# A change to a kernel

A Trainium2 kernel in Tile. Each change is traced through the code before it is run; then its result is given, and at the end why.

## The inputs

From the reference program:

~~~python
D_MODEL = 1024
BATCH = 1
SEQ = 512
DEPTH = 4
N_MIXERS = 3
N_MLA_LAYERS = (DEPTH + 2) // 3
N_DIL_LAYERS = (DEPTH + 1) // 3
N_RWKV_LAYERS = DEPTH // 3
MLA_HEADS = 16
MLA_Q_LORA = 384
MLA_KV_LORA = 256
MLA_NOPE = 64
MLA_ROPE = 32
MLA_V = 64
ROPE_THETA = 10000.0
Q_BLOCK = 128
DIL_GROUPS = ((128, 1), (512, 4), (2048, 16))
DIL_HEADS = 16
DIL_HEAD_DIM = 64
DIL_BLOCK = 128
RWKV_HEAD = 64
RWKV_HEADS = D_MODEL // RWKV_HEAD
RWKV_DECAY_LORA = 64
RWKV_A_LORA = 64
RWKV_GATE_LORA = 160
RWKV_GN_EPS = 64e-5
D_FF = 2752
CONV_WIDTH = 3
ALPHA = (2 * DEPTH) ** 0.25
BETA = (8 * DEPTH) ** -0.25
LN_EPS = 1e-5
RMS_EPS = 1e-6
NEG_INF = -1e30
kernel_name = "hybrid_mla_dilated_rwkv7_convffn_deepnorm"
~~~

The reference program's inputs, by name, type and shape:

~~~text
x: float32 [1, 512, 1024]
positions: int32 [1, 512]
ln_g: float32 [4, 2, 1024]
ln_b: float32 [4, 2, 1024]
mla_w_down: float32 [2, 1024, 672]
mla_q_norm: float32 [2, 384]
mla_kv_norm: float32 [2, 256]
mla_w_uq: float32 [2, 384, 1536]
mla_w_ukv: float32 [2, 256, 2048]
mla_w_o: float32 [2, 1024, 1024]
dil_w_qkv: float32 [1, 1024, 9216]
dil_w_o: float32 [1, 1024, 1024]
rwkv_mu: float32 [1, 6, 1024]
rwkv_w_rkv: float32 [1, 3, 1024, 1024]
rwkv_w0: float32 [1, 1024]
rwkv_w1: float32 [1, 1024, 64]
rwkv_w2: float32 [1, 64, 1024]
rwkv_a0: float32 [1, 1024]
rwkv_a1: float32 [1, 1024, 64]
rwkv_a2: float32 [1, 64, 1024]
rwkv_g1: float32 [1, 1024, 160]
rwkv_g2: float32 [1, 160, 1024]
rwkv_k_k: float32 [1, 1024]
rwkv_k_a: float32 [1, 1024]
rwkv_r_k: float32 [1, 16, 64]
rwkv_ln_w: float32 [1, 1024]
rwkv_ln_b: float32 [1, 1024]
rwkv_w_o: float32 [1, 1024, 1024]
ffn_w_in: float32 [4, 1024, 5504]
ffn_conv_w: float32 [4, 3, 2752]
ffn_conv_b: float32 [4, 2752]
ffn_w_out: float32 [4, 2752, 1024]
~~~

## The kernel

This version passes the check below. Parts that the changes do not touch are left out, as marked.

~~~python
import math
from contextlib import ExitStack
import concourse.bass as bass
import concourse.tile as tile
from concourse import mybir
from concourse._compat import with_exitstack
F32 = mybir.dt.float32
F32R = mybir.dt.float32r
BF16 = mybir.dt.bfloat16
I32 = mybir.dt.int32
AF = mybir.ActivationFunctionType
OP = mybir.AluOpType
PSUM = bass.MemoryType.PSUM
D = 1024
S = 512
DEPTH = 4
KD = D // 128
NT = S // 128
# ... lines 19 to 25 left out
HALVES = (slice(0, S // 2), slice(S // 2, S))
# ... lines 27 to 34 left out
class Chunk:
    def __init__(self, loads, pieces, view):
        self.loads, self.pieces, self.view, self.place = loads, pieces, view, None
# ... lines 38 to 43 left out
def block(w, k0, nk, cols):
# ... lines 45 to 60 left out
    pieces = []
    if full:
        pieces.append((lambda t: view(t)[:, :full, :],) * 2)
    if full < nk:
        pieces.append((lambda t: view(t)[:64, full, :],) * 2 + (lambda t: view(t)[64:, full, :],))
    return Chunk(loads, pieces, view)
# ... lines 67 to 70 left out
class Stream:
    def __init__(self, nc, pool, ahead_load=6, ahead_split=2, raw_bufs=4, bufs=3):
        self.nc, self.pool = nc, pool
        self.al, self.asp, self.rb, self.sb = ahead_load, ahead_split, raw_bufs, bufs
# ... lines 75 to 86 left out
    def _split(self, i, engine=None):
# ... lines 88 to 91 left out
            hi = self.pool.tile([128, WMAX], F32R, tag="whi", name="whi", bufs=self.sb)
            lo = self.pool.tile([128, WMAX], F32R, tag="wlo", name="wlo", bufs=self.sb)
        for dst, src, *low in c.pieces:
# ... lines 95 to 130 left out
        self.net, self.ids, self.n = net, ids, 0
# ... lines 132 to 134 left out
        return self.net.ps.tile(list(shape), F32, tag=f"b{i}", name=f"b{i}")
# ... lines 136 to 140 left out
class Net:
    def __init__(self, ctx, tc, ins, out):
# ... lines 143 to 145 left out
        self.wpool = ctx.enter_context(tc.tile_pool(name="wts", bufs=1))
        self.ps = ctx.enter_context(tc.tile_pool(name="ps", bufs=1, space=PSUM))
# ... lines 148 to 153 left out
        self.xh = [self.act.tile([128, S], F32R, tag=f"xh{i}", name=f"xh{i}") for i in range(KD)]
        self.xl = [self.act.tile([128, S], F32R, tag=f"xl{i}", name=f"xl{i}") for i in range(KD)]
# ... lines 156 to 199 left out
    def start(self):
        nc, tc, ins = self.nc, self.tc, self.ins
        kinds = {k for k, _, _ in SUBLAYERS}
        ps = Banks(self, range(8))
        with tc.tile_pool(name="in_sb", bufs=1) as sb:
# ... lines 205 to 224 left out
            for sub in self.subs:
                if isinstance(sub, RWKV):
                    sub.load()
# ... lines 228 to 232 left out
            for k in range(KD):
                nc.scalar.activation(self.xh[k], p[k], AF.Copy)
                nc.vector.tensor_copy(self.x[k], p[k])
                (nc.gpsimd if k % 3 else nc.vector).tensor_tensor(self.xl[k], self.x[k], self.xh[k].bitcast(F32), op=OP.subtract)
# ... lines 237 to 239 left out
    def rope_tables(self, sb):
# ... lines 241 to 254 left out
        for i, f in enumerate(ROPE_FREQ):
# ... lines 256 to 267 left out
        def sine():
# ... lines 269 to 279 left out
            nc.scalar.activation(rope, a, AF.Sin, scale=sc[:, 2:3])
            nc.sync.dma_start(self.rope, rope)
        return sine
    def mm3(self, out, wh, wl, xh, xl, first, last, skip=None):
        nc = self.nc
        skip = {"skip_group_check": True} if skip else {}
        nc.tensor.matmul(out, wh, xh, start=first, stop=False, **skip)
        nc.tensor.matmul(out, wh, xl, start=False, stop=False, **skip)
        nc.tensor.matmul(out, wl, xh, start=False, stop=last, **skip)
# ... lines 289 to 296 left out
    def panel(self, acc, w, ks, rhs, cols=None, final=KD - 1, first=0, skip=False):
        cols = cols or slice(0, S)
        wh, wl = w
        for m, a in enumerate(acc):
            cs = slice(m * 128, (m + 1) * 128)
            for j, kk in enumerate(ks, first):
                xh, xl, r = rhs(kk)
                if r == 64:
                    self.nc.tensor.matmul(a[:, cols], wh[:, j, cs], xh[:, cols], start=False, stop=False)
                    self.nc.tensor.matmul(a[:, cols], wh[:, j, cs], xl[:, cols], start=False, stop=True)
                else:
                    self.mm3(a[:, cols], wh[:, j, cs], wl[:, j, cs], xh[:, cols], xl[:, cols], kk == 0, kk == final, skip)
    def rhs(self, kk):
        return self.xh[kk], self.xl[kk], 128
    def scratch(self, tag):
        return self.act.tile([128, S], F32, tag=tag, name="scr_" + tag)
    def align(self, pool, name="align"):
        pool.tile([128, 96], F32, name=name)
    def renew(self, k):
        self.xh[k], self.xl[k] = (self.act.tile([128, S], F32R, tag=f"{n}{k}", name=f"{n}{k}") for n in ("xh", "xl"))
    def head(self, acc, more):
        pool = self.nc.gpsimd if self.pending else None
        w = [self.w.get()] + [self.w.get(True, pool) for _ in range(2 if self.pending else 1)]
        parts = HALVES if self.pending else (slice(0, S),)
        for n, cols in enumerate(parts):
            for kk in range(4 * len(w)):
                a, k = (acc, kk) if kk < KD else (more, kk - KD)
                ws = [[t[:, kk % 4, m * 128:(m + 1) * 128] for t in w[kk // 4]] for m in range(2)]
                xh, xl = self.xh[k][:, cols], self.xl[k][:, cols]
                start = k == 0 and (n == 0 or a is acc)
                for p, (wh, wl) in zip(a, ws):
                    self.nc.tensor.matmul(p[:, cols], wh, xh, start=start, stop=False, skip_group_check=True)
                    self.nc.tensor.matmul(p[:, cols], wl, xh, start=False, stop=False, skip_group_check=True)
                for p, (wh, wl) in zip(a, ws):
                    self.nc.tensor.matmul(p[:, cols], wh, xl, start=False, stop=k == KD - 1, skip_group_check=True)
                if n == 0 and kk in (2, 5, 7):
                    self.settle(1)
                if n == len(parts) - 1 and kk % 4 == 3:
                    self.w.drop()
        self.headed = parts if len(w) > 2 else ()
    def rest(self, more):
# ... lines 338 to 355 left out
    def project(self, i):
        self.ln_begin()
        for p in range(3):
# ... lines 359 to 366 left out
            for m, a in enumerate(acc):
# ... lines 368 to 375 left out
    def tail(self, part, add, rest, i, w):
        n = rest[-1][0] + 1
# ... lines 378 to 383 left out
        for k, _ in enumerate(self.ln_stats(0)):
            if k == 3 and n == 2:
                run(add(1, 0))
        for j, ks in rest[:-1]:
            part(1, j, ks)
        if self.last:
# ... lines 390 to 392 left out
            part(1, *rest[-1])
# ... lines 394 to 396 left out
            stats = self.ln_stats(1)
            next(stats)
            next(out)
            run(first)
            run(stats)
            run(out)
            return
        parts = self.parts
        apply = self.ln_apply(0, i, w, parts)
        if n > 2:
            next(apply)
            part(1, *rest[-1])
        else:
            part(1, *rest[-1])
# ... lines 411 to 416 left out
        stats = self.ln_stats(1)
        if self.mixing:
            self.mixing = [seq(f, lambda: run(stats, 2)) for f in self.mixing]
        run(apply)
        if self.next:
            run(stats)
        def end_stats():
            run(stats)
        def first():
            self.apply = self.ln_apply(1, i, w, parts)
# ... lines 427 to 431 left out
        self.pending, self.norm = [end_stats, first, second], (i, w, parts)
# ... lines 433 to 448 left out
    def ln_center(self):
# ... lines 450 to 452 left out
        nc.scalar.activation(self.c, p, AF.Copy, scale=float(KD // half))
# ... lines 454 to 459 left out
    def ln_sum(self, j, cols=slice(0, S)):
        nc, x, s1, s2 = self.nc, self.x[j][:, cols], self.s1[:, cols], self.s2[:, cols]
        if j == 0:
            nc.scalar.activation(s2, x, AF.Square)
            return
        q = self.lnpool.tile([128, S], F32, tag="q", name="q", bufs=2)[:, cols]
        nc.scalar.activation(q, x, AF.Square)
# ... lines 467 to 494 left out
    def ln_stats(self, h):
# ... lines 496 to 502 left out
        var, rstd, nmr = (sm[:, j * n:(j + 1) * n] for j in range(3))
# ... lines 504 to 506 left out
        nc.vector.scalar_tensor_tensor(var, mu, -1.0, mu, op0=OP.mult, op1=OP.mult)
        yield
        nc.vector.scalar_tensor_tensor(var, st[:, n:2 * n], LN_EPS, var, op0=OP.add, op1=OP.add)
        yield
        yield from self.rsqrt_steps(self.lnpool, var, rstd, n)
        nc.vector.tensor_tensor(nmr, mu, rstd, op=OP.mult)
        self.lnv[h] = rstd, nmr
    def ln_apply(self, h, i, w, parts):
# ... lines 515 to 517 left out
        for j, c in enumerate(self.lnv[h]):
# ... lines 519 to 522 left out
        for p in range(0, KD, 2):
# ... lines 524 to 526 left out
            hs = [self.xh[k][:, cols] for k in ks]
            gs = [dict(scale=self.lnp[:, gb + k:gb + k + 1], bias=self.lnp[:, 64 + gb + k:64 + gb + k + 1]) for k in ks]
# ... lines 529 to 531 left out
            for j, k in enumerate(ks):
                if parts:
                    nc.scalar.activation(hs[j], xs[j], AF.Identity, **gs[j])
                nc.scalar.activation(xs[j], xs[j], AF.Identity, **gs[j])
                if parts:
                    nc.gpsimd.tensor_tensor(self.xl[k][:, cols], xs[j], hs[j].bitcast(F32), op=OP.subtract)
# ... lines 538 to 540 left out
    def rows(self, i, w):
        r = {}
        for n, v in (("xh", "ln_g"), ("xl", "ln_b")):
            for j in range(2):
                t = r[v, j] = self.scratch(f"{n}{j}")
                self.nc.sync.dma_start(t, self.ins[v][i, w:w + 1, j * S:(j + 1) * S].to_broadcast([128, S]))
        return r
    def output(self, h):
# ... lines 549 to 561 left out
        o = [self.scratch(("xh", "xl")[h] + str(2 + m)) for m in range(4)]
        for (t, j), o_ in zip(places, o):
            c = t - h * n
            nc.scalar.activation(o_, banks[t, j], AF.Identity, scale=rstd[:, c:c + 1], bias=nmr[:, c:c + 1])
        yield
        for m, ((t, j), o) in enumerate(zip(places, o)):
# ... lines 568 to 570 left out
    def finish(self):
        if self.last:
# ... lines 573 to 588 left out
class FFN:
    KF = 22
    def __init__(self, net, idx, i):
        self.net, self.i = net, i
# ... lines 593 to 605 left out
        c.pieces = [(lambda b, k=k: b[:, k, :], lambda t, k=k: src(t)[:, k, :]) for k in range(5)]
        c.pieces.append((lambda b: b[:64, 5, :], lambda t: src(t)[:64, 5, :], lambda b: b[64:, 5, :]))
# ... lines 608 to 611 left out
    def emit(self):
        net, nc, tc = self.net, self.net.nc, self.net.tc
        with ExitStack() as st:
# ... lines 615 to 622 left out
            for p in range(self.KF):
# ... lines 624 to 631 left out
                elif p == 1:
                    net.rest(more)
# ... lines 634 to 642 left out
                nc.scalar.activation(t[:r], pa[:r], AF.Identity, scale=c[2], bias=c[3])
# ... lines 644 to 655 left out
            for p in range(3):
# ... lines 657 to 661 left out
                for m, a in enumerate(acc):
# ... lines 663 to 675 left out
class MLA:
    DRAIN = "bbqbbqbbbqbqbb"
    def __init__(self, net, idx, i):
        self.net, self.idx, self.i = net, idx, i
# ... lines 680 to 692 left out
    def pe_chunk(wd, kc):
# ... lines 694 to 697 left out
        pieces = [(lambda t, a=a, n=n: view(t)[:, :, a:a + n], lambda t, b=b, n=n: raw(t)[:, :, b:b + n])
# ... lines 699 to 703 left out
        return Chunk(loads, pieces, view)
# ... lines 705 to 713 left out
    def qk_chunk(wq, wkv, p):
# ... lines 715 to 722 left out
        sq = wq.rearrange("(k p) (h c) -> p k h c", p=128, c=96)
        sk = wkv.rearrange("(k p) (h c) -> p k h c", p=128, c=128)
        loads = [(lambda t: rq(t).rearrange("p k h c -> p k (h c)"),
                  sq[:, :, 2 * p:2 * p + 2, :].rearrange("p k h c -> p k (h c)"))]
        loads += [(lambda t, k=k: rk(t)[:, k], sk[:, k, 2 * p:2 * p + 2, :64]) for k in range(2)]
        pieces = [(lambda t: vq(t)[:, :, :, :96], rq),
# ... lines 729 to 731 left out
        return Chunk(loads, pieces, lambda t: (vq(t), vk(t)))
    def emit(self):
        net, nc, tc = self.net, self.net.nc, self.net.tc
# ... lines 735 to 740 left out
    def latents(self, sb):
        net, nc = self.net, self.net.nc
# ... lines 743 to 755 left out
        def keep(m, p):
            g = m // 3
            first = g not in rms
            q = sb.tile([128, S], F32, tag="sq" if first else "sqt", name="sq", bufs=2)
            nc.scalar.activation(q, p, AF.Square)
# ... lines 761 to 771 left out
        def stats(g):
            p = R.next()
            for t in range(NT):
                nc.tensor.matmul(p[:, t:t + 1], rms[g][:, t * 128:(t + 1) * 128], net.ones_d[:, 0:1],
                                 start=True, stop=True)
            sm = sb.tile([128, 2 * NT], F32, tag="rms_sm", name="rms_sm", bufs=2)
            nc.vector.tensor_scalar(sm[:, :NT], p[:, :NT], float(D) / (MLA_KV_LORA if g else MLA_Q_LORA), RMS_EPS,
                                    op0=OP.mult, op1=OP.add)
            net.rsqrt(sb, sm[:, :NT], sm[:, NT:], NT)
            rms[g] = sm[:, NT:]
        def norm(g):
# ... lines 783 to 786 left out
            for n, m in enumerate(ms):
# ... lines 788 to 806 left out
        net.rest(b)
        stats(1)
# ... lines 809 to 818 left out
        stats(0)
# ... lines 820 to 823 left out
    def heads(self, sb, ch, cl, kpe, v):
        net, nc = self.net, self.net.nc
# ... lines 826 to 831 left out
        wts = {}
        def project(h):
# ... lines 834 to 854 left out
            hi, lo = q[h] = [sb.tile([128, S], F32R, tag=n, name="q", bufs=2) for n in ("sq", "sqt")]
# ... lines 856 to 858 left out
        def scores(h):
# ... lines 860 to 879 left out
            for t in range(NT):
                nc.scalar.activation(ev[t], sv[t], AF.Exp, scale=MLA_SCALE, bias=sm[:, 4 + t:5 + t],
                                     accum_out=sm[:, 8 + t:9 + t])
# ... lines 883 to 906 left out
        def output(h):
# ... lines 908 to 915 left out
            net.split(o[0], net.xh[h // 2], net.xl[h // 2])
# ... lines 917 to 932 left out
class Dilated:
    HEADS = 16
    SCALE = 64.0 ** -0.5
# ... lines 936 to 938 left out
        self.net, self.i = net, i
# ... lines 940 to 955 left out
        net, nc, tc = self.net, self.net.nc, self.net.tc
# ... lines 957 to 972 left out
    def drain(self):
        net = self.net
        def split(p):
            net.nc.scalar.activation(net.xh[p], self.o[p], AF.Copy)
            (net.nc.gpsimd if p < self.LATE else net.nc.vector).tensor_tensor(net.xl[p], self.o[p], net.xh[p].bitcast(F32), op=OP.subtract)
# ... lines 978 to 993 left out
    def queries_keys(self, p):
        net, sb = self.net, self.sb
        for g in range(3):
# ... lines 997 to 1000 left out
            elif p == 0 and g == 1:
                net.rest(acc)
# ... lines 1003 to 1014 left out
    def values(self, n):
        net, nc, sb = self.net, self.net.nc, self.sb
        for g in range(3):
            acc = [self.G.next() for _ in range(2)]
            for kc in range(2):
                wh, wl = net.w.get()
                for t in range(NT):
                    out = acc[t // 2][:, (t % 2) * 256:(t % 2) * 256 + 256]
                    for k in range(4):
                        kk = kc * 4 + k
                        ts = slice(t * 128, (t + 1) * 128)
                        xh, xl = net.xh[kk][:, ts], net.xl[kk][:, ts]
                        first = kk == 0 and t % 2 == 0
                        nc.tensor.matmul(out, xh, wh[:, k, :], start=first, stop=False, skip_group_check=True)
                        nc.tensor.matmul(out, xh, wl[:, k, :], start=False, stop=False, skip_group_check=True)
                        nc.tensor.matmul(out, xl, wh[:, k, :], start=False, stop=kk == KD - 1, skip_group_check=True)
# ... lines 1031 to 1044 left out
    def log(self, y, s, t):
# ... lines 1046 to 1048 left out
        nc.scalar.activation(t, y, AF.Exp, scale=-1.0)
# ... lines 1050 to 1056 left out
    def attention(self, p):
        net, nc, sb = self.net, self.net.nc, self.sb
        st = {}
        scale = self.SCALE
        a, b = 2 * p, 2 * p + 1
        def scores(part, half):
# ... lines 1063 to 1084 left out
            for h, bank in zip((a, b), banks):
# ... lines 1086 to 1091 left out
                nc.vector.tensor_scalar(sm[:, 1, o:o + 2], sm[:, 0, o:o + 2], -scale, None, op0=OP.mult)
                for j in range(2):
                    c0 = 128 if first and j == 0 else 0
                    nc.scalar.activation(P[:, 2 * half + j, c0:], bank[:, j, c0:], AF.Exp, scale=scale,
                                         bias=sm[:, 1, o + j:o + j + 1], accum_out=sm[:, 2, o + j:o + j + 1])
# ... lines 1097 to 1123 left out
            bank = st["oB" if part else "oA"] = self.OB.next()
            v = [self.v[p // 2, g] for g in range(3)]
            for t in range(NT):
                for g in (1, 2) if part else (0,):
                    w = 128 if part or t == NT - 1 else 256
                    for h in (2 * p, 2 * p + 1):
                        hc = slice((h % 4) * 64, (h % 4) * 64 + 64)
                        src = st["PT", h][:, 4 + t, g * 128 - 128:g * 128] if part else st["PT", h][:, t, :w]
                        nc.tensor.matmul(bank[(h % 2) * 64:(h % 2) * 64 + 64, t * 128:t * 128 + w], v[g][:, t, hc], src,
                                         start=g == 1 if part else t == 0, stop=g == 2 if part else t == NT - 1, skip_group_check=True)
        def logs():
            lse = st["lse"] = sb.tile([128, 8, 2, 64], F32, tag="lse", name="lse")
            for h in range(2):
                sm = st["sm", 2 * p + h]
                self.log(sm[:, 0, :], sm[:, 2, :], sm[:, 3, :])
                nc.gpsimd.tensor_tensor(lse[:, :, h, :], sm[:, 0, :, None].to_broadcast([128, 8, 64]),
                                        sm[:, 1, :, None].to_broadcast([128, 8, 64]), op=OP.subtract)
        def combine():
            lse = st["lse"]
            la = self.T.next()
            lb = self.T.next()
            for n, bank in enumerate((la, lb)):
                for t in range(NT):
                    nc.tensor.transpose(bank[:, t * 128:(t + 1) * 128],
                                        lse[:, n * 4 + t].rearrange("p h c -> p (h c)"), net.ident)
            e = sb.tile([128, S], F32, tag="ce", name="ce")
            ob = sb.tile([128, S], F32, tag="cb", name="cb")
            def inorder(t):
                return t.rearrange("p (r i) -> p i r", r=4)
            def pairs(t):
                return t.rearrange("p (i r) -> p i r", r=4)
            o = self.o[p]
            nc.scalar.activation(pairs(e), inorder(lb), AF.Copy)
            nc.scalar.activation(pairs(ob), inorder(st["oB"]), AF.Copy)
            nc.vector.tensor_tensor(e, e, la, op=OP.subtract)
            nc.vector.tensor_tensor(o, st["oA"], ob, op=OP.subtract)
            nc.scalar.activation(e, e, AF.Tanh, scale=-0.5)
            nc.vector.scalar_tensor_tensor(o, e, 1.0, o, op0=OP.add, op1=OP.mult)
            nc.vector.scalar_tensor_tensor(o, o, 0.5, ob, op0=OP.mult, op1=OP.add)
        def seq(*fs):
            def run():
                for f, *x in fs:
                    f(*x)
            return run
        return [seq((scores, 0, 0)), seq((scores, 0, 1)), seq((normalize, a, 0), (normalize, b, 0), (scores, 1, 0)),
                seq((scores, 1, 1)), seq((transposes, a, 0), (transposes, b, 0), (normalize, a, 1), (normalize, b, 1)),
                seq((logs,), (transposes, a, 1), (transposes, b, 1)), seq((output, 0), (output, 1)), seq((combine,))]
class RWKV:
    C = 64
    NCH = S // 64
    GN_EPS = 64e-5
    DECAY = -0.5 * math.exp(-0.5)
# ... lines 1176 to 1191 stand in the diff
        self.net, self.idx, self.i = net, idx, i
        ins = net.ins
        self.w = {n: ins["rwkv_" + n][idx] for n in ("mu", "w_rkv", "w0", "w1", "w2", "a0", "a1", "a2", "g1", "g2", "k_k",
                                                    "k_a", "r_k", "ln_w", "ln_b", "w_o")}
        w = self.w
        plan = []
        def square(j, p):
            for kc in range(2):
                plan.append(block(w["w_rkv"][j], kc * 4, 4, [(p * 256, 256)]))
        def values(h):
            for kc in range(4):
                plan.append(block(w["w_rkv"][2], kc * 2, 2, [(h * 512, 512)]))
        def decay(h):
            cs = slice(h * 512, (h + 1) * 512)
            plan.append(Chunk([(lambda t: t[:64, :512], w["w2"][:, cs]),
                               (lambda t: t[64:65, :512], w["w0"][cs].rearrange("(o n) -> o n", o=1))],
                              [(lambda t: t[:65, :512],) * 2], lambda t: t[:65, :512]))
        values(0)
        plan.append(self.down(w["w1"]))
        values(1)
        plan.insert(5, plan.pop(4))
        plan.insert(8, self.down(w["a1"]))
        decay(0)
        for kc in range(2):
            plan.append(self.gate_down(w["g1"], kc))
        plan.append(Chunk([(lambda t: t[:64], w["a2"])], [(lambda t: t[:64],) * 2 + (lambda t: t[64:],)], lambda t: t))
        square(0, 0)
        square(1, 0)
        decay(1)
        for j, p in ((1, 1), (0, 1), (1, 2), (1, 3), (0, 2), (0, 3)):
            square(j, p)
        plan.append(Chunk([(lambda t: t, w["g2"][:128])], [(lambda t: t,) * 2], lambda t: t))
        plan.append(Chunk([(lambda t: t[:32], w["g2"][128:])],
                          [(lambda t: t[:32],) * 2 + (lambda t: t[64:96],), (lambda t: t[32:64], lambda t: t[:32], None)],
                          lambda t: t[:96]))
        plan += output_chunks(w["w_o"], halves=True)
        net.w.plan(plan)
    @staticmethod
    def down(w):
        def view(t):
            return t.rearrange("p (k n) -> p k n", k=KD)
        def raw(t):
            return t[:, :512].rearrange("p (k n) -> p k n", k=KD)
        return Chunk([(raw, w.rearrange("(k p) n -> p k n", p=128))],
                     [(lambda t: view(t)[:, :, :64], raw, lambda t: view(t)[:, :, 64:])], view)
    @staticmethod
    def gate_down(w, kc):
        def view(t):
            return t[:, :768].rearrange("p (k n) -> p k n", k=4)
        def raw(t):
            return t[:, :640].rearrange("p (k n) -> p k n", k=4)
# ... lines 1243 to 1245 left out
    def load(self):
        w = self.w
        rows = [w["mu"].rearrange("j (k p) -> (j k) p", p=128)]
        rows += [w[n].rearrange("(k p) -> k p", p=128) for n in ("a0", "k_k", "k_a")]
        rows += [w["r_k"].rearrange("(k h) n -> k (h n)", h=2)] + [w[n].rearrange("(k p) -> k p", p=128) for n in ("ln_b", "ln_w")]
        self.par = self.net.columns("rwkvp", rows)
    def emit(self):
        net, nc, tc = self.net, self.net.nc, self.net.tc
# ... lines 1254 to 1279 left out
        net, nc, C = self.net, self.net.nc, self.C
# ... lines 1281 to 1317 left out
    def first(self, scratch):
        return self.mix(2, (self.net.xh, self.net.xl), HALVES[0], scratch)
    def mix(self, j, dst, cols=slice(0, S), scratch=None):
        net, nc = self.net, self.net.nc
        rest = slice(max(cols.start, 1), cols.stop)
        before = slice(rest.start - 1, rest.stop - 1)
        def stage(k):
            x = net.x[k]
            t = scratch(k) if scratch else self.xs[k % 4]
# ... lines 1327 to 1330 left out
            else:
                nc.scalar.activation(t[:, cols], x[:, cols], AF.Copy, scale=keep)
            nc.vector.scalar_tensor_tensor(t[:, rest], x[:, before], self.par[:, c:c + 1], t[:, rest], op0=OP.mult, op1=OP.add)
# ... lines 1334 to 1339 left out
        net = self.net
# ... lines 1341 to 1347 left out
        net.pending = []
# ... lines 1349 to 1359 left out
        net.pending = [lambda: some(2), lambda: some(2), end]
# ... lines 1361 to 1366 left out
        return self.net.lnpool.tile([128, S], F32, tag="q", name="keep", bufs=2)
    def keep(self, name, rows, cols, psum, n, func=None, **kw):
        net, nc = self.net, self.net.nc
# ... lines 1370 to 1376 left out
    def slot(self, n=1):
# ... lines 1378 to 1382 left out
    def square(self, banks, x, p, store, keep=False):
        net = self.net
        acc = [banks.next() for _ in range(2)]
        for kc in range(2):
            wh, wl = net.w.get(keep)
            for j in range(4):
                kk = kc * 4 + j
                for m, a in enumerate(acc):
# ... lines 1391 to 1395 left out
    def decays(self, banks, h):
        net = self.net
        wh, wl = net.w.get()
        for t in range(NT):
# ... lines 1400 to 1402 left out
            self.keep("th", ts, slice(h * 512, (h + 1) * 512), p, 0, AF.Tanh, scale=0.5)
            yield
    def projections(self):
        net, nc, sb = self.net, self.net.nc, self.sb
        G = Banks(net, range(6))
        A = net.xh, net.xl
# ... lines 1409 to 1421 left out
        def narrow(acc, w, n, xh, xl, kk):
            last = kk == KD - 1
            nc.tensor.matmul(acc[:2 * n], w, xh, start=kk == 0, stop=False, skip_group_check=True)
            nc.tensor.matmul(acc[:n], w[:, :n], xl, start=False, stop=last, skip_group_check=True)
# ... lines 1426 to 1437 left out
        def parts():
# ... lines 1439 to 1465 left out
        for kc in range(4):
# ... lines 1467 to 1470 left out
            if kc == 0:
                hw = self.hw = parts()
# ... lines 1473 to 1479 left out
            if kc == 2:
                ha = parts()
# ... lines 1482 to 1488 left out
        hg = self.hg = parts() + parts()[:1]
# ... lines 1490 to 1501 left out
        for p, n in ((acc[0], 128), (add(acc[1], 32), 32)):
            t = hidden()[:n]
            nc.scalar.activation(t, p, AF.Tanh, scale=0.5)
# ... lines 1505 to 1512 left out
        self.early[1].update({n: self.kr[1][:, k * S:(k + 1) * S] for k, n in enumerate(("r", "k", "th", "a"))})
        mix = self.mix(1, C)
        wa = net.w.get()[0]
        def rate(m):
            cs = slice(m * 128, (m + 1) * 128)
            p = G.next()
            nc.tensor.matmul(p, wa[:, cs], ha[0], start=True, stop=False)
            nc.tensor.matmul(p, wa[:64, cs], ha[1][:64], start=False, stop=True)
            self.keep("a", cs, slice(0, S), p, 0, AF.Tanh, scale=0.5, bias=self.der[:, 48 + m:49 + m])
        self.queue += [[mix[m], lambda m=m: rate(m)] for m in range(KD)]
# ... lines 1523 to 1527 left out
    def fill(self):
        net, nc = self.net, self.net.nc
        G = Banks(net, (5, 6))
        yield from self.decays(G, 1)
        x = dict(r=(net.xh, net.xl), k=self.mixed)
        for n, q in (("k", 1), ("r", 1), ("k", 2), ("k", 3), ("r", 2), ("r", 3)):
            yield from self.square(G, x[n], q, lambda m, p: self.keep(n, slice((2 * q + m) * 128, (2 * q + m + 1) * 128), slice(0, S), p, m))
            if (n, q) == ("k", 3):
                net.x = [net.act.tile([128, S], F32, tag=f"x{k}", name=f"x{k}") for k in range(KD)]
                t = self.place(1, F32)
                self.kr.append(t[:, :4 * S])
                self.ab = [t[:, k * 2 * S:(k + 1) * 2 * S] for k in (2, 3)]
        (wh, wl), (ws, _) = net.w.get(), net.w.get(keep=True)
        for m in range(KD):
            cs = slice(m * 128, (m + 1) * 128)
            p = G.next()
            net.mm3(p, wh[:, cs], wl[:, cs], *self.hg[:2], True, False)
            nc.tensor.matmul(p, ws[:, cs], self.hg[2][:96], start=False, stop=True)
            self.keep("g", cs, slice(0, S), p, m)
            yield
        yield
    def engine(self, name):
        nc = self.net.nc
        return {"A": nc.scalar, "V": nc.vector, "P": nc.gpsimd}[self.ENGINES[name]]
    def copy(self, name, dst, src, scale=1.0, bias=0.0):
        e = self.ENGINES[name]
        if e == "A":
            self.net.nc.scalar.activation(dst, src, AF.Copy, scale=scale, bias=bias)
        elif scale == 1.0 and bias == 0.0:
            self.engine(name).tensor_copy(dst, src)
        elif bias == 0.0:
            self.engine(name).tensor_scalar(dst, src, scale, None, op0=OP.mult)
        else:
            self.engine(name).tensor_scalar(dst, src, bias, None, op0=OP.add)
    def two_in(self, name, dst, a, b, op=OP.mult):
        self.engine(name).tensor_tensor(dst, a, b, op=op)
    def recurrence(self):
        net, nc, sb = self.net, self.net.nc, self.sb
        self.P = Banks(net, (0, 1, 2))
        self.XU, self.SB = Banks(net, (3,)), Banks(net, (4,))
        self.OB = Banks(net, (7, 2))
        self.fm, self.rv, self.o, self.gn, self.slots = {}, {}, {}, {}, {}
        N, T = 4 * self.NCH, 3 * self.NCH
        B = [self.place(n, F32R) for n in range(2)]
        B = self.inner = [[t[:, k * S:(k + 1) * S] for k in range(KD)] for t in B]
        self.mixed = B[1], [None] * KD
        bx = [sb.tile([128, 2, 2, self.NCH, self.C], F32, tag="bx", name="bx", bufs=2).rearrange("p a b c t -> p (a b c t)")
              for _ in range(2)]
        self.xs, first = ([t[:, k * S:(k + 1) * S] for k in range(4)] for t in bx)
        self.early = [dict(zip(("r", "k", "th", "a"), first)), {}]
        self.late, self.spared, self.kr = False, 0, []
        self.projections()
        net.w.lent_raw = 1
        side = {t: [] for t in range(-self.FILL - 4, 4 * T)}
        def put(at, fs):
            for t, f in zip(at, fs):
# ... lines 1584 to 1591 stand in the diff
            if g < 3:
                put([(g + 1) * T + t for t in self.FINISH], self.finish(g, [(0, NT)]))
        start = net.begin((0, 1, 5, 6), [(p, ks) for p in range(2) for ks in ((0, 1), (2,), (3,))]
                          + [(p, (4, 5)) for p in range(2)])
        put(range(3 * T + 18, 3 * T + 22), start)
        last = self.finish(3, [(0, NT - 1), (NT - 1, NT)])
        put([3 * T + t for t in self.LAST], last)
        self.queue = [side[t] for t in range(-self.FILL - 4, -4)]
        self.shared = None
        fill = self.fill()
        for _ in range(self.FILL):
            next(fill)
            self.slot()
        self.late = True
        for step in range(2):
            self.values(step)
        for t in range(-4, 0):
            for f in side[t]:
                f()
        for step in range(N):
            for j, f in enumerate(self.chain(step)):
                f()
                if next(fill, fill) is fill and 3 * step + j < T:
                    self.P.ids = (0, 1, 5, 6)
                for q in side[3 * step + j]:
                    q()
            if step + 2 < N:
                self.values(step + 2)
# ... lines 1620 to 1626 stand in the diff
    def inputs(self, g):
        nc, sb, C, NCH = self.net.nc, self.sb, self.C, self.NCH
        self.fm[g] = dict(ab=[], kr=self.kr[g % 3][:, :4 * S].rearrange("p (a c k t) -> p a c k t", a=2, c=NCH, k=2),
                          pc=sb.tile([128, 2, NCH], F32, tag="pc", name="pc", bufs=3),
                          bx=sb.tile([128, 2, 2, NCH, C], F32, tag="bx", name="bx", bufs=2))
    def features(self, g):
        net, nc, sb, C = self.net, self.net.nc, self.sb, self.C
        pairs = [{}, {}]
        def tmp(tag):
            return net.lnpool.tile([128, S], F32, tag=tag, name="tmp_" + tag, bufs=2 if tag == "q" else 1)
        def col(base, pr):
            return self.par[:, base + 2 * g + pr:base + 2 * g + pr + 1]
        def der(base, pr):
            return self.der[:, base + 2 * g + pr:base + 2 * g + pr + 1]
        def chunks(t):
            return t.rearrange("p (c t) -> p c t", c=self.NCH)
        def load(pr):
            st, p = pairs[pr], 2 * g + pr
            if g == 0:
                st.update(self.early[pr])
            tiles = net.x[4:] if pr == 0 else net.x[:4] if g < 2 else [net.scratch(n) for n in ("xh4", "xl4", "xh5", "xl5")]
            if g:
                st["th"], st["k"], st["r"], st["a"] = tiles
            nc.sync.dma_start(st["th"].rearrange("p (t n) -> p t n", t=NT),
                              self.d["th"][:, p * 128:(p + 1) * 128].rearrange("(t p) n -> p t n", p=128))
            for n in "kra" if g else "a":
                nc.sync.dma_start(st[n], self.d[n][p * 128:(p + 1) * 128])
        def decay(pr):
            if g not in self.fm:
                self.inputs(g)
            f, st = self.fm[g], pairs[pr]
            th = st["th"]
            bank = self.P.next()
            for t in range(NT):
                nc.tensor.matmul(bank[:, t * 128:(t + 1) * 128], th[:, t * 128:(t + 1) * 128], self.tri, start=True, stop=True)
            st["e"], st["ei"] = (tmp("q"), tmp("q")) if pr else (tmp("s1"), tmp("s2"))
            nc.scalar.activation(st["e"], bank, AF.Exp)
            nc.scalar.activation(st["ei"], bank, AF.Exp, scale=-1.0)
            nc.vector.tensor_copy(f["pc"][:, pr, :], chunks(st["e"])[:, :, C - 1])
            nc.scalar.activation(th, st["k"], AF.Square, scale=col(56, pr))
        def per_head(bank, pr, w):
            for t in range(NT):
                nc.tensor.matmul(bank[:, 8 * pr + 2 * t:8 * pr + 2 * t + 2], pairs[pr]["th"][:, t * 128:(t + 1) * 128], w,
                                 start=True, stop=True)
        sums = {}
        def norm(pr):
            if pr == 0:
                sums["n"] = self.P.next()
            per_head(sums["n"], pr, self.two)
            if pr == 0:
                return
            v = pairs[0]["w"] = sb.tile([128, 32], F32, tag="nrm", name="nrm", bufs=1)
            nc.vector.tensor_scalar(v[:, :16], sums["n"][:, :16], 1e-24, None, op0=OP.max)
            net.rsqrt(sb, v[:, :16], v[:, 16:], 16)
        def scale(pr):
            st = pairs[pr]
            bank = self.P.next()
            for t in range(NT):
                for h, r in enumerate(self.H):
                    n = 16 + 8 * pr + 2 * t + h
                    nc.tensor.matmul(bank[r, t * 128:(t + 1) * 128], pairs[0]["w"][:, n:n + 1].to_broadcast([128, 64]), net.ident,
                                     start=True, stop=True)
            kk, k, a = st["th"], st["k"], st["a"]
            u = sb.tile([128, S], F32, tag="u", name="u", bufs=2)
            if self.ENGINES["u"] == "A":
                nc.scalar.activation(u, a, AF.Identity, scale=der(56, pr), bias=der(64, pr))
            else:
                self.engine("u").tensor_scalar(u, a, der(56, pr), der(64, pr), op0=OP.mult, op1=OP.add)
            nc.vector.scalar_tensor_tensor(kk, k, col(56, pr), bank, op0=OP.mult, op1=OP.mult)
            self.two_in("ku", k, k, u)
            self.two_in("akk", a, a, kk)
# ... lines 1698 to 1718 left out
        return ([lambda f=f, pr=pr: f(pr) for f in (load, decay, norm, scale) for pr in range(2)]
                + [lambda pr=pr, w=w, n=n: products(pr, w, n) for n in range(2) for pr in range(2) for w in range(2)]
                + [lambda pr=pr: bonus(pr) for pr in range(2)])
    def blocks(self, g):
        net, nc, sb, C, B = self.net, self.net.nc, self.sb, self.C, self.B
        st = {}
        def gram(n):
# ... lines 1726 to 1739 left out
            for h, r in enumerate(self.H):
                nc.sync.dma_start(self.dl[g][h, n, :, :C * C].rearrange("k (s t) -> s k t", s=C), ab[r, :, 0, 0, :])
        def load():
            p, x = net.lnpool.tile([128, S], F32, tag="c", name="blk_c"), self.places()
            st["p"] = p[:, :B * B].rearrange("p (s t) -> p s t", s=B)
            st["x"] = x.rearrange("p (o i c) -> p o i c", o=2, i=B)
            st["t"] = p[:, B * B:]
            full = self.dl[g][:]
            step = B * C + B
            nc.sync.dma_start(st["p"], bass.AP(tensor=full.tensor, offset=full.offset, ap=[[step, 128], [C, B], [1, B]]))
            prep = self.engine("prep")
            prep.memset(x[:, B * B:], 0.0)
            prep.memset(x[:, B * B::B + 1], 1.0)
            prep.tensor_scalar(st["p"], st["p"], -0.5, None, op0=OP.mult)
# ... lines 1754 to 1764 left out
        def spread():
            f = self.fm[g]
            for i, t in ((1, "xc"), (0, "xd")):
                f[t] = self.sb.tile([128, 4, 4, B], F32, tag=t, name=t, bufs=1)
                for h, r in enumerate(self.H):
                    v = self.dinv[g][i].rearrange("(h m b) i c -> h m b i c", h=2, m=16)[h]
                    nc.sync.dma_start(f[t][r].rearrange("p n k c -> p (n k) c"), v.rearrange("m b i c -> (b i) m c"))
        return ([lambda n=n: gram(n) for n in range(4)] + [load] + [lambda j=j: solve(range(j, min(j + 5, B - 1)))
                                                                  for j in range(0, B - 1, 5)] + [store, spread])
    def inverse(self, g, n):
        net, nc, sb, C, B = self.net, self.net.nc, self.sb, self.C, self.B
        st = {}
        s = {}
        def both():
            return sb.tile([128, 2, 4, C], F32, tag="xx", name="xx", bufs=2)
# ... lines 1780 to 1791 left out
        def base():
            self.slots[g, n] = s
            f = self.fm[g]
            xx = st["xx"] = both()
# ... lines 1796 to 1810 left out
        def up0():
# ... lines 1812 to 1815 left out
            xx = st["xx"] = both()
# ... lines 1817 to 1829 left out
    def values(self, step):
        nc, sb = self.net.nc, self.sb
# ... lines 1832 to 1834 left out
        for h, r in enumerate(self.H):
            src = self.d["v"][c * 64:(c + 1) * 64, (2 * g + h) * 128:(2 * g + h + 1) * 128]
            nc.sync.dma_start(self.rv[step]["v"][r].rearrange("p a n -> p (a n)"), src)
    def chain_out(self, step):
        net, nc = self.net, self.net.nc
        g, c = divmod(step, self.NCH)
        f, rv = self.fm[g], self.rv.pop(step)
        if c == 0:
            tiles = net.x[2 * g % 4:2 * g % 4 + 2] if g else [net.scratch(n) for n in ("xh2", "xl2")]
# ... lines 1844 to 1851 left out
        for n, term in enumerate(terms):
# ... lines 1853 to 1856 left out
        if c % 2:
            for h, bank in enumerate(self.ob):
                for pr in range(2):
                    nc.scalar.activation(self.o[g][pr][:, c // 2, h * 64:h * 64 + 64], bank[:, pr, :], AF.Identity,
                                         accum_out=self.gn[g][:, 0, pr, c - 1 + h:c + h])
    def chain(self, step):
        net, nc, sb = self.net, self.net.nc, self.sb
        g, c = divmod(step, self.NCH)
        st = {}
        last = c == self.NCH - 1
        def products(bank, left, right, start, stop):
            for pr in range(2):
                for r in self.H:
                    nc.tensor.matmul(bank[r, pr], left(r, pr), right[r, pr], start=start and pr == 0, stop=stop,
                                     skip_group_check=True)
        def first():
            f, rv = self.fm[g], self.rv[step]
            ab, k = f["ab"][c // 2], c % 2
            bank = self.XU.next((128, 2, 64))
            products(bank, lambda r, pr: ab[r, 2 * pr + k, 1, 0], rv["v"], True, c == 0)
            if c:
                products(bank, lambda r, pr: f["kr"][r, pr, c, 0], rv["s"], False, True)
            self.copy("cx", rv["x"], bank)
            if not last:
                bank = st["s"] = self.SB.next((128, 2, 64))
                if c:
                    for r in self.H:
                        nc.tensor.matmul(bank[r].rearrange("p a n -> p (a n)"), net.ident[r, r], rv["s"][r].rearrange("p a n -> p (a n)"),
                                         start=True, stop=False, skip_group_check=True)
                bxt = self.slots[g, c // 2]["bxt"]
                products(bank, lambda r, pr: bxt[r, 2 * pr + k, 1], rv["v"], c == 0, False)
        def second():
            if c:
                self.chain_out(step - 1)
            s, rv = self.slots[g, c // 2], self.rv[step]
            bank = self.XU.next((128, 2, 64))
            products(bank, lambda r, pr: s["xt"][r, 2 * pr + c % 2], rv["x"], True, True)
            self.copy("cu", rv["u"], bank, scale=-0.5)
        def third():
            if last:
                return
            f, s, rv, new, bank = self.fm[g], self.slots[g, c // 2], self.rv[step], self.rv[step + 1]["s"], st["s"]
            products(bank, lambda r, pr: s["bxt"][r, 2 * pr + c % 2, 0], rv["u"], False, True)
            nc.vector.tensor_tensor(new, bank, f["pc"][:, :, c:c + 1].to_broadcast([128, 2, 64]), op=OP.mult)
        return [first, second, third]
    def finish(self, g, parts):
        net, nc, sb = self.net, self.net.nc, self.sb
        st = [{}, {}]
        def heads(t, ts):
            return t[:, ts[0]:ts[1], :].rearrange("p t (h c) -> p (t h) c", h=2)
        def cols(t, ts):
            return t[:, ts[0] * 128:ts[1] * 128]
        def stats(k, ts):
            return self.gn[g][:, k, :, 2 * ts[0]:2 * ts[1]]
# ... lines 1911 to 1932 stand in the diff
            w = v.rearrange("p a (b n) -> p a b n", b=2)
            nc.vector.tensor_scalar(w[:, 0], stats(2, ts), 1.0 / 64, self.GN_EPS, op0=OP.mult, op1=OP.add)
            net.rsqrt(sb, v[:, 0], v[:, 1], 2 * n)
            nc.vector.tensor_copy(stats(3, ts), w[:, 1])
            nc.vector.tensor_tensor(stats(0, ts), stats(1, ts), w[:, 1], op=OP.mult)
# ... lines 1938 to 1945 stand in the diff
            banks = [net.ps.tile([128, S], F32, tag=t, name="gate") if g == 3 else self.P.next() for t in ("b3", "b4")]
            for t in range(*ts):
                for bank, x in zip(banks, (self.o[g][pr], st[pr]["v"])):
                    nc.tensor.transpose(bank[:, t * 128:(t + 1) * 128], x[:, t, :], net.ident)
            if ts[0] == 0:
                net.renew(p)
            u = cols(sb.tile([128, S], F32, tag="u", name="y", bufs=2), ts)
            y = cols(st[pr]["q"], ts)
            nc.scalar.activation(u, cols(banks[0], ts), AF.Identity, scale=self.par[:, 88 + p:89 + p], bias=self.par[:, 80 + p:81 + p])
            nc.vector.tensor_tensor(u, u, cols(banks[1], ts), op=OP.add)
# ... lines 1956 to 1965 stand in the diff
    net = Net(ctx, tc, ins, out)
    subs = [KINDS[kind](net, idx, i) for kind, idx, i in SUBLAYERS]
    net.subs = subs
    net.start()
    for n, s in enumerate(subs):
        net.parts = n < len(subs) - 1 and not isinstance(subs[n + 1], RWKV)
        net.last = n == len(subs) - 1 and isinstance(s, FFN)
        net.next = subs[n + 1] if n < len(subs) - 1 and not net.parts else None
        s.emit()
    net.finish()
_INS = ["x", "positions", "ln_g", "ln_b", "mla_w_down", "mla_q_norm", "mla_kv_norm", "mla_w_uq", "mla_w_ukv",
        "mla_w_o", "dil_w_qkv", "dil_w_o", "rwkv_mu", "rwkv_w_rkv", "rwkv_w0", "rwkv_w1", "rwkv_w2", "rwkv_a0",
        "rwkv_a1", "rwkv_a2", "rwkv_g1", "rwkv_g2", "rwkv_k_k", "rwkv_k_a", "rwkv_r_k", "rwkv_ln_w", "rwkv_ln_b",
        "rwkv_w_o", "ffn_w_in", "ffn_conv_w", "ffn_conv_b", "ffn_w_out"]
def kernel(**inputs):
    import numpy as _np
    import concourse.bacc as _bacc
    import concourse.tile as _tile
    from concourse import mybir as _mybir
    from concourse.bass_utils import run_bass_kernel_spmd as _run
    nc = _bacc.Bacc("TRN2", target_bir_lowering=False, num_devices=1)
    arrays, ins = {}, {}
    for name in _INS:
        a = _np.ascontiguousarray(inputs[name])
        arrays[f"in_{name}_dram"] = a
        ins[name] = nc.dram_tensor(f"in_{name}_dram", a.shape, _mybir.dt.from_np(a.dtype), kind="ExternalInput").ap()
    out = nc.dram_tensor("out_0_dram", (1, S, D), F32, kind="ExternalOutput").ap()
    with _tile.TileContext(nc) as tc:
        kernel_body(tc, ins, out)
    r = _run(nc, [arrays], core_ids=[0])
    return r.results[0]["out_0_dram"]
~~~

## The check

Each version is built for the chip and then run in the instruction-level simulator with its race detector on. The run must end, and the outputs must be finite and agree with the reference within bounds. A version can fail by a data race, a semaphore race, a deadlock, NaN or inf, wrong values, a read of memory that it has not written, or a refusal by the build. The simulator fills memory that was never written with NaN and refuses most reads of bytes that still belong to an earlier tile. Tile gives a tile its slot at its first write; tiles of one tag take their slots in the order in which the code first writes them, while other ready work may be reordered; a deadlock over slots is found when the kernel is built.

## Change 1, to the kernel above

~~~diff
--- before.py
+++ after.py
@@ -1176,16 +1176,15 @@
     B = 16
     H = (slice(0, 64), slice(64, 128))
     FILL = 59
-    STEADY = (-16, -17, -16, -14, -13, -11, -9, -6, -8, -7, -5, -4, -3, -2, -1, 0, 1, 1,
-              1, 3, 5, 7, 8, 9, 10, 11, 17, 17)
-    SECOND = (-16, -21, -10, -18, -5, -4, -3, -4, -3, -1, -2, 0, 1, 2, 2, 3, 4, 4)
+    STEADY = (-19, -20, -18, -16, -15, -14, -12, -9, -6, -11, -5, -8, -4, -10, -3, -7, -2, -2,
+              -2, 0, 2, 4, 5, 6, 7, 8, 14, 14)
     FIRST = (-60, -60, -59, -59, -59, -58, -58, -49, -54, -47, -49, -48, -53, -47, -48, -46, -43, -43,
              -45, -45, -43, -41, -40, -38, -38, -37, -32, -30)
-    INVERSE = (1, 5, 4, 4, 6, 6)
+    INVERSE = (-1, 4, 0, 2, 3, 5)
     START = (-23, -22, -12, -9, -9, 1)
-    INVERSE0 = (4, 2, 4, 4, 4, 5)
-    FINISH = (2, 4, 5, 6, 7, 7, 11, 11)
-    LAST = (19, 20, 20, 23, 23, 23)
+    INVERSE0 = (-1, 3, 1, 2, 4, 5)
+    FINISH = (1, 2, 2, 3, 4, 5, 6, 7, 8, 9, 10, 11, 12, 13, 14, 15, 16, 17, 18, 20, 22)
+    LAST = (2, 3, 8, 9, 14, 15, 20, 20, 21, 21, 22, 22, 23, 23, 23)
     ENGINES = dict(kr="V", akk="V", solve="P", gate="V", u="A", ku="V", bet="V", chi="V", kap="V", kap0="A",
                    rho="V", prep="P", xi="A", ex="V", bxt="A", x="A", xt="A", cx="A", cu="A", vb="P", low="P")
     def __init__(self, net, idx, i):
@@ -1584,8 +1583,6 @@
                 side[t].append(f)
         for g in range(4):
             at = self.STEADY if g else self.FIRST
-            if g == 1:
-                at = self.SECOND + at[len(self.SECOND):]
             put([max(g - 1, 0) * T + t for t in at], self.features(g) + self.blocks(g))
             for n in range(4):
                 put([g * T + 6 * (n - 1) + t for t in (self.INVERSE if n else self.INVERSE0 if g else self.START)], self.inverse(g, n))
@@ -1620,7 +1617,9 @@
             if step % self.NCH == self.NCH - 1:
                 self.chain_out(step)
         net.w.lent = net.w.lent_raw = 0
-        for f in last[8:10] + last[6:7] + start[4:5] + last[10:12] + last[7:8] + start[5:] + last[12:]:
+        n = len(self.LAST)
+        gates, rest = last[n:n + 2], last[n + 2:]
+        for f in rest[:3] + gates[:1] + start[4:5] + rest[3:5] + gates[1:] + start[5:] + rest[5:]:
             f()
     def place(self, n, dtype):
         return self.sb.tile([128, KD * S], dtype, tag=f"G{n}", name=f"G{n}")
@@ -1911,22 +1910,20 @@
         def each(ts, pr):
             return [(self.o[g][pr][:, t, h * 64:h * 64 + 64], lambda k, n=2 * t + h: self.gn[g][:, k, pr, n:n + 1])
                     for t in range(*ts) for h in range(2)]
-        def mean(ts, pr):
+        def load(pr):
             s, p = st[pr], 2 * g + pr
+            v, s["q"] = net.x[4 + 2 * pr:6 + 2 * pr] if g == 3 else [net.scratch(f"{n}{6 + pr}") for n in ("xh", "xl")]
+            v = s["v"] = v.rearrange("p (t n) -> p t n", t=NT)
+            for h in range(2):
+                c = (4 * g + 2 * h + pr) * 64
+                nc.sync.dma_start(v[:, :, h * 64:(h + 1) * 64], self.d["v"][:, c:c + 64].rearrange("(t p) n -> p t n", p=128))
+            nc.sync.dma_start(s["q"], self.d["g"][p * 128:(p + 1) * 128])
+        def var(t, pr):
             if pr == 0:
-                nc.vector.tensor_scalar(stats(1, ts), stats(0, ts), -1.0 / 64, None, op0=OP.mult)
-            if ts[0] == 0:
-                v, s["q"] = net.x[4 + 2 * pr:6 + 2 * pr] if g == 3 else [net.scratch(f"{n}{6 + pr}") for n in ("xh", "xl")]
-                v = s["v"] = v.rearrange("p (t n) -> p t n", t=NT)
-                for h in range(2):
-                    c = (4 * g + 2 * h + pr) * 64
-                    nc.sync.dma_start(v[:, :, h * 64:(h + 1) * 64], self.d["v"][:, c:c + 64].rearrange("(t p) n -> p t n", p=128))
-                nc.sync.dma_start(s["q"], self.d["g"][p * 128:(p + 1) * 128])
-        def var(ts):
-            for pr in range(2):
-                u = sb.tile([128, S], F32, tag="u", name="sq", bufs=2)
-                for n, (o, k) in enumerate(each(ts, pr)):
-                    nc.scalar.activation(u[:, n * 64:n * 64 + 64], o, AF.Square, bias=k(1), accum_out=k(2))
+                nc.vector.tensor_scalar(stats(1, (t, t + 1)), stats(0, (t, t + 1)), -1.0 / 64, None, op0=OP.mult)
+            u = sb.tile([128, S], F32, tag="u", name="sq", bufs=2)
+            for n, (o, k) in enumerate(each((t, t + 1), pr)):
+                nc.scalar.activation(u[:, n * 64:n * 64 + 64], o, AF.Square, bias=k(1), accum_out=k(2))
         def rate(ts):
             n = 2 * (ts[1] - ts[0])
             v = sb.tile([128, 2, 2, 8], F32, tag="gv", name="gv", bufs=1).rearrange("p a b n -> p a (b n)")[:, :, :2 * n]
@@ -1938,8 +1935,8 @@
             for pr in range(2):
                 v, b = heads(st[pr]["v"], ts), 8 * pr + 2 * ts[0]
                 self.two_in("vb", v, v, self.fm[g]["bonus"][:, b:b + n, None].to_broadcast([128, n, 64]))
-        def scale(ts, pr):
-            for o, k in each(ts, pr):
+        def scale(t, pr):
+            for o, k in each((t, t + 1), pr):
                 nc.scalar.activation(o, o, AF.Identity, scale=k(3), bias=k(0))
         def gate(ts, pr):
             p = 2 * g + pr
@@ -1956,10 +1953,11 @@
             self.two_in("gate", y, y, u)
             nc.scalar.activation(cols(net.xh[p], ts), y, AF.Copy)
             self.two_in("low", cols(net.xl[p], ts), y, cols(net.xh[p], ts).bitcast(F32), OP.subtract)
-        def both(f, ts):
-            return [lambda pr=pr: f(ts, pr) for pr in range(2)]
-        return [f for ts in parts for f in both(mean, ts) + [lambda ts=ts, f=f: f(ts) for f in (var, rate)]
-                + both(scale, ts) + both(gate, ts)]
+        def pieces(f, ts):
+            return [lambda t=t, pr=pr: f(t, pr) for t in range(*ts) for pr in range(2)]
+        return [lambda pr=pr: load(pr) for pr in range(2)] + [
+            f for ts in parts for f in pieces(var, ts) + [lambda ts=ts: rate(ts)] + pieces(scale, ts)
+            + [lambda ts=ts, pr=pr: gate(ts, pr) for pr in range(2)]]
 KINDS = {"ffn": FFN, "mla": MLA, "dil": Dilated, "rwkv": RWKV}
 @with_exitstack
 def kernel_body(ctx, tc, ins, out):
~~~

### Trace

1. The diff, hunk by hunk.
 - Constants: STEADY is retimed and SECOND goes. INVERSE, INVERSE0, FINISH (8 to 21 entries) and LAST (6 to 15) are retimed. START, FIRST and FILL stay.
 - Placement loop: group 1 now uses STEADY whole.
 - After the loop: the final order of `last` and `start` is rebuilt from `n = len(self.LAST)`.
 - `finish`: `mean` becomes `load(pr)` (DMAs into `net.x[4:8]` or the scratch tags xh6, xl6, xh7, xl7). `var` and `scale` work per (t, pr), touching tag "u" and `gn`. The return list is rebuilt. The `gate` body is unchanged and takes PSUM banks from `self.P` for g < 3, and b3/b4 for g = 3.

2. Do the list lengths match? Features give 4·2 + 8 + 2 = 18 pieces and blocks give 4 + 1 + 3 + 2 = 10, so 28; the new STEADY has 18 + 10 = 28. `finish(g, [(0, 4)])` gives 2 loads + 8 var + 1 rate + 8 scale + 2 gate = 21, and FINISH has 21. `finish(3, [(0,3),(3,4)])` gives 2 + (6+1+6+2) + (2+1+2+2) = 24. LAST has 15, covering loads, six var, rate and six scale. Then `last[15:17]` is the two gates of the first part, and the remaining 7 are var, var, rate, scale, scale, gate, gate. The closing line runs `rest[:3]`, a gate, `start[4]`, `rest[3:5]`, a gate, `start[5:]`, `rest[5:]`: each piece once and in a valid order.

3. Does the new per-t `var` of group 3 read `o` too early? With T = 24, `chain_out(step - 1)` runs in `second` at slot 3·step + 1. For t = 0 the odd chunk is c = 1, drained at 3T+7; LAST puts var(0) at 3T+8 and 3T+9. For t = 1 it is 3T+13 against 14 and 15; for t = 2 it is 3T+19 against 20 and 20. For t = 3 the drain is the explicit `chain_out` after the last step, and var(3) is in `rest`, later. Each `stats(1)` slice is written in the pr = 0 call, ahead of both Squares. That holds.

4. Group 2 finish: chain_out for its last step runs right after the step's three slots, before slot 3T. Loads are at 3T+1 and 3T+2, var from 3T+2 to 3T+9, rate at 3T+10, scale from 3T+11 to 3T+18. The scratch tiles xh6, xl6, xh7, xl7 of group 1 were last read at 2T+22, before they are taken again. No issue there.

5. Group 1 on STEADY: load(1) is at -20 and load(0) at -19 (previously -21 and -16). `net.x` is remade in `fill` after the ("k", 3) square. The queue starts at -63, so -20 is its 44th entry; the earlier -21 entry already relied on the remade tiles. `kr[1]`, which holds group 0's early pair, is last used by group 0 at -43, while group 1's products start at -11. Closed as far as the printed lines go.

6. Out-of-order products: w = 1 for pr 0 is now at -11, w = 0 at -6, both after scale(0) at -12; w = 1 for pr 1 is at -8 after scale(1) at -9. The products' body (lines 1698 to 1718) is left out, so whether w = 1 needs something from w = 0 cannot be told.

7. Inverses: for chunk pair n the pieces land at gT + 6(n-1) + (-1, 4, 0, 2, 3, 5) (for n = 0 with INVERSE0 or START instead), at the latest at gT + 6n - 1, and side work there runs before `first` of step 2n. For n = 0 the first piece is at gT - 7, after `spread` at (g-1)T + 14 = gT - 10. The order suffices in the printed part.

8. Now the banks of the retimed gates. The gate has
 `banks = [net.ps.tile(...) if g == 3 else self.P.next() for t in ("b3", "b4")]`,
 so each gate of group 2 takes two consecutive banks of `self.P`. The loop sets `self.P.ids = (0, 1, 5, 6)` once the fill is used up before slot T. The two gates together take four consecutive entries: each of b0, b1, b5, b6 once.
 Group 2's finish is put at `(g + 1) * T + t` = 3T + t, so with FINISH ending in 20, 22 its gates are at 3T+20 (p = 4) and 3T+22 (p = 5). Before the change both were at 3T+11.

9. Who else holds those banks? `start = net.begin((0, 1, 5, 6), ...)`, with the first four pieces at `range(3 * T + 18, 3 * T + 22)`: 3T+18, 19, 20, 21. As the list is printed, these are (0,(0,1)), (0,(2,)), (0,(3,)), (1,(0,1)). They open the output projection's accumulators in tags b0, b1, b5, b6, and the pool is `bufs=1`. Before the change the gates at 3T+11 were first written, read and gone ahead of slot 3T+18; now they come after it.

10. Could the accumulators be finished and released before the gates need them? The same `begin` list ends with `(p, (4, 5)) for p in range(2)`: both column parts also contract over `xh[4]`, `xh[5]`. `start[4:]` runs only after the chain loop. So an accumulator opened at 3T+18 stays live until the (4,5) matmuls and later ones have been added and it has been read.

11. Where do `xh[4]` and `xh[5]` come from? From these gates: `net.renew(p)` with p = 2g + pr = 4 and 5, then `nc.scalar.activation(cols(net.xh[p], ts), y, AF.Copy)`, where y depends on u, which is read from `cols(banks[0], ts)` and `cols(banks[1], ts)`.
 The loop closes: a gate tile of tag b0 (say) is first written after the accumulator of tag b0, so it waits for that accumulator's release; the accumulator waits for matmuls with `xh[4]` and `xh[5]`; those wait for the gate's transposes into its bank.

12. Does some rotation escape? Suppose part 0 holds b0, b1 and part 1 holds b5, b6, the latter opened only at 3T+21. If the gate for p = 4 (3T+20) draws b5, b6, it goes through; the gate for p = 5 (3T+22) then draws b0, b1, which have been open since 3T+18 and need `xh[5]`. In the opposite rotation p = 4 is stuck at once, and any mixed rotation meets an open bank too. Even with the older ids (0, 1, 2), four draws would meet b0 and b1.

13. Can reordering save it? Other ready work may move, but tiles of one tag are first written in the order of the code, and the `start` pieces at 3T+18 stand ahead of both gates. The body of `begin` is left out; its bank tuple and list of ks are printed and carry the argument. Group 0 and 1 gates, at T+20 and T+22 and at 2T+20 and 2T+22, have no open accumulators and pass. Group 3's use b3 and b4 after the chain and are clear.

14. Weighing. Lengths, the data order of var and scale, and the final ordering hold. The gates of group 2 moved past the opening of accumulators in the very banks they draw from, and those accumulators need the gates' result. That cycle is over slots and is on every schedule, so it should be found when the kernel is built, before any value is computed. The forecast is a deadlock; the unseen part of `begin` is the remaining doubt.

Verdict before the run: it deadlocks (chance of passing: 8 in 100).

### Result

The version deadlocked.

~~~text
DeadlockException: Deadlock detected!
Tile scr_xh0_27093 (needed by I-27094, InstDMACopy from kernel.py::546) is waiting for a slot of tag 'xh0' of pool 'act' (bufs=1); all of that tag's slots are held by xh0_17077.
Tile scr_xl0_27097 (needed by I-27098, InstDMACopy from kernel.py::546) is waiting for a slot of tag 'xl0' of pool 'act' (bufs=1); all of that tag's slots are held by xl0_17078.
Tile scr_xh1_27095 (needed by I-27096, InstDMACopy from kernel.py::546) is waiting for a slot of tag 'xh1' of pool 'act' (bufs=1); all of that tag's slots are held by xh1_17170.
Tile scr_xl1_27099 (needed by I-27100, InstDMACopy from kernel.py::546) is waiting for a slot of tag 'xl1' of pool 'act' (bufs=1); all of that tag's slots are held by xl1_17171.
Tile b0_18781 (needed by I-18783, InstMatmult from kernel.py::1946) is waiting for a slot of tag 'b0' (without tag= or offset=, a tile's tag is its name) of pool 'ps' (bufs=1); all of that tag's slots are held by acc_18726.
Tile b1_18782 (needed by I-18784, InstMatmult from kernel.py::1946) is waiting for a slot of tag 'b1' (without tag= or offset=, a tile's tag is its name) of pool 'ps' (bufs=1); all of that tag's slots are held by acc_18727.
Tile b5_18884 (needed by I-18886, InstMatmult from kernel.py::1946) is waiting for a slot of tag 'b5' (without tag= or offset=, a tile's tag is its name) of pool 'ps' (bufs=1); all of that tag's slots are held by acc_18822.
Tile b6_18885 (needed by I-18887, InstMatmult from kernel.py::1946) is waiting for a slot of tag 'b6' (without tag= or offset=, a tile's tag is its name) of pool 'ps' (bufs=1); all of that tag's slots are held by acc_18823.
Tile gate_18980 (needed by I-18982, InstMatmult from kernel.py::1946) is waiting for a slot of tag 'b4' of pool 'ps' (bufs=1); all of that tag's slots are held by gate_18954.
[cut]
~~~

## Trying a fix

Steps 9 to 12 found it: group 2's gate tiles b0_18781, b1_18782, b5_18884 and b6_18885 wait for acc_18726, acc_18727, acc_18822 and acc_18823. FINISH's closing 20 and 22 set it off; both gates must precede `start` at 3T+18, yet the gate for p = 5 must follow the last scale there.

~~~diff
--- before.py
+++ after.py
@@ -1184,5 +1184,5 @@
     START = (-23, -22, -12, -9, -9, 1)
     INVERSE0 = (-1, 3, 1, 2, 4, 5)
-    FINISH = (1, 2, 2, 3, 4, 5, 6, 7, 8, 9, 10, 11, 12, 13, 14, 15, 16, 17, 18, 20, 22)
+    FINISH = (1, 2, 2, 3, 4, 5, 6, 7, 8, 9, 10, 11, 12, 13, 14, 15, 16, 17, 18, 18, 18)
     LAST = (2, 3, 8, 9, 14, 15, 20, 20, 21, 21, 22, 22, 23, 23, 23)
     ENGINES = dict(kr="V", akk="V", solve="P", gate="V", u="A", ku="V", bet="V", chi="V", kap="V", kap0="A",
~~~

FINISH keeps 21 entries. `put` appends, so slot 3T+18 runs the last scale, both gates, then `start[0]`; the gates write their banks before any accumulator. For groups 0 and 1 the gates now draw four banks of `self.P` in a row at T+18 and 2T+18, beside an inverse begun one slot earlier. A bank held across its left-out pieces, or the reordered products of step 6, could still fail. A pass is likely. Chance of passing: 82 in 100.

The patched version passed the check.

The patched version passed the check, which bears out the order; it was not run on a chip. The patch cures the fault. It gives up the gates' spacing at 20 and 22. The try's "both gates must precede `start` at 3T+18" is too strong: only the gate that draws b0 and b1 has to; the other has until 3T+21. Putting `start` later is another place, untried. The forecast's worry over left-out pieces was a guess.

## Why change 1 failed

The deciding rule is that tiles of one tag are first written in code order, and with `bufs=1` the later tile waits for the earlier one's release. It comes from the stated check; the order of the pieces comes from the code. Before the change the gates of group 2 stood at 3T+11, ahead of `start`, which protected the banks. The waits of the `scr_` and `gate_` tiles are likely consequences.

On a chip. The build stops while the instructions are being ordered, so no program exists and nothing reaches a chip.

The trace in hindsight. The forecast was right and by the right cause. Steps 8 to 11 decided it, and they hold.

Step 12 left the rotation open; the message shows one gate waiting for b0 and b1 and the other for b5 and b6. The doubt in step 14 about the omitted body of `begin` is settled: the acc tiles do hold the slots. Steps 5 and 6 rested partly on left-out lines; the patched version keeps STEADY and the inverses of the change, so those placements pass the check.

To carry over. When retiming work that first writes a tile, list which tiles hold the slots of its tag at the new place, and whether releasing them needs the moved work's output; here these were open accumulators in PSUM.
